# A change to a kernel

A Trainium2 kernel in raw Bass. Each change is traced through the code before it is run; then its result is given, and at the end why.

## The inputs

From the reference program:

~~~python
D_MODEL = 1024
BATCH = 1
SEQ = 256
DEPTH = 2
GRID_W = 64
CTX_LEN = 256
N_MOD = 9
NA_HEADS = 8
HEAD_DIM = 64
NA_WIDTH = NA_HEADS * HEAD_DIM
NA_KH = 8
NA_KW = 16
POOL_GROUPS = 4
POOL_CH = 128
POOL_WIDTH = POOL_GROUPS * POOL_CH
POOL_WINDOWS = (2, 4, 8, 16)
MIX_WIDTH = NA_WIDTH + POOL_WIDTH
IN_WIDTH = 3 * NA_WIDTH + POOL_WIDTH
D_FF = 2816
ROPE_THETA = 10000.0
ROPE_PAIRS = HEAD_DIM // 4
RMS_EPS = 1e-6
NEG_INF = -1e30
N_MIXERS = 2
N_ATTN_LAYERS = (DEPTH + 1) // 2
N_MLSTM_LAYERS = DEPTH // 2
DIL_CONFIGS = ((128, 1), (512, 4), (2048, 16))
N_GROUPS = len(DIL_CONFIGS)
ATTN_HEADS = 8
ATTN_HEAD_DIM = 128
ATTN_WIDTH = ATTN_HEADS * ATTN_HEAD_DIM
ATTN_IN_WIDTH = N_GROUPS * 3 * ATTN_WIDTH
ROT_DIM = ATTN_HEAD_DIM // 4
ROPE_THETA_2 = 500000.0
BLOCK = 128
MLSTM_HEADS = 8
MLSTM_QK_DIM = D_MODEL // 2 // MLSTM_HEADS
MLSTM_V_DIM = D_MODEL // MLSTM_HEADS
QK_WIDTH = MLSTM_HEADS * MLSTM_QK_DIM
MLSTM_CHUNK = 64
CONV_WIDTH = 4
_drawn_inputs = setup_inputs
def setup_inputs(seed=0):
    out = dict(first_inputs(seed))
    for name, value in second_inputs(seed + 1).items():
        if name != "x":
            out[name + "_2"] = value
    return out
def setup_inputs(seed=0):
    import zlib
    import numpy as np
    out = dict(_drawn_inputs(seed))
    spreads = {}
    factors = {'na_rpb': 8.0,
     'attn_norm_2': 2.963,
     'mlstm_conv_b_2': 26.423,
     'mlstm_ig_bias_2': 64.0,
     'mlstm_norm_2': 3.299,
     'mlstm_fg_bias_2': 43.776,
     'mlstm_head_gain_2': 5.546}
    for name, (base, spread) in spreads.items():
        noise = np.random.default_rng([zlib.crc32(name.encode()), seed]).standard_normal(out[name].shape)
        drawn = base * np.exp(spread * noise) if base else spread * noise
        out[name] = jnp.asarray(drawn.astype(out[name].dtype))
    for name, factor in factors.items():
        out[name] = (out[name] * factor).astype(out[name].dtype)
    return out
~~~

## The kernel

This version passes the check below. Parts that the changes do not touch are left out, as marked.

~~~python
from contextlib import ExitStack
import numpy as np
import concourse.bass as bass
from concourse import mybir
F32 = mybir.dt.float32
F32R = mybir.dt.float32r
I32 = mybir.dt.int32
ALU = mybir.AluOpType
ACT = mybir.ActivationFunctionType
AX = mybir.AxisListType.X
D = 1024
DFF = 2816
# ... lines 13 to 15 left out
RAW = 2
FIRST = 7
# ... lines 18 to 35 left out
class Steps:
    def __init__(self, sem, by=1):
        self.sem, self.by, self.n, self.table, self.known = sem, by, 0, {}, False
    def up(self, *names):
        self.n += self.by
        for name in names:
            assert self.table.get(name, self.n) == self.n and (self.known or name not in self.table), (name, self.n)
            self.table[name] = self.n
        return self.sem, self.by
    def at(self, name):
        return self.sem, self.table[name] if self.known else 1
class Waits:
    def __init__(self, e):
        self.e, self.had = e, {}
    def wait_ge(self, sem, value):
        if self.had.get(sem.name, 0) < value:
            self.had[sem.name] = value
            self.e.wait_ge(sem, value)
class Dry:
    def then_inc(self, sem, by):
        return self
# ... lines 57 to 63 left out
        self.queue, self.of, self.before = [(b, None) for b in range(NP)], {}, {}
    def take(self, fill):
        self.of[fill], self.before[fill] = self.queue.pop(0)
# ... lines 67 to 69 left out
class Feed:
    def __init__(self, units, order):
        self.units, self.order = units, order
# ... lines 73 to 77 left out
        self.next, self.count, self.through = 0, 0, set()
        self.until = 8
        self.sums, self.picked, self.summed, self.ticks = 0, 0, [], 0
    def unit(self):
# ... lines 82 to 115 left out
    def every(self):
# ... lines 117 to 132 left out
SIDE = {(0, 0): [(0, 2), (0, 3), (0, 4), (0, 5)], (0, 1): [(0, 8), (1, 0), (1, 1), (1, 2)], (1, 0): [(1, 5), (1, 6)]}
SIDE_DOWN = {(0, 0): [(0, 6), (0, 7)], (0, 1): [(1, 3), (1, 4)], (1, 0): [(1, 7), (1, 8)]}
WARM = {("F00", 0): 8, ("F11", 0): 12, ("AT", 0): 8, ("AT", 1): 5, ("G0", 1): 6, ("ML", 1): 6, ("G1", 1): 6}
FOLDED = (0, 0)
SIDE_AT, SIDE_DOWN_AT = range(2, NF // 2 - 1), range(2, NF // 2 - 3)
def streams(l, v):
    return 1 if l and v >= 5 else 2
def weight_stream(a):
# ... lines 141 to 173 left out
    def push_gu(w, key=None):
        us = units_of(("gu", w))
        side = side_of(SIDE.get(key, []), SIDE_AT)
# ... lines 177 to 181 left out
    def push_down(w, key=None):
        side = side_of(SIDE_DOWN.get(key, []), SIDE_DOWN_AT)
# ... lines 184 to 200 left out
    at = {"att": len(stream)}
# ... lines 202 to 220 left out
def build(nc, a, out):
    with ExitStack() as ctx:
        def sb(name, shape, dt=F32):
            return ctx.enter_context(nc.sbuf_tensor(name, shape, dt))
        def sem(name):
            return ctx.enter_context(nc.semaphore(name))
        units, order, first_of = weight_stream(a)
# ... lines 228 to 232 left out
        SHORT = (Hcut[:, 0, :, 0:256], Hcut[:, 0, :, 256:512])
# ... lines 234 to 251 left out
        rope2 = sb("rope2", [128, 2, 2, 32])
        arena = sb("arena", [128, AR])
# ... lines 254 to 264 stand in the diff
            v = arena[:, off:off + n]
            if len(dims) == 2:
                v = v.rearrange("p (a b) -> p a b", a=dims[0])
            elif len(dims) == 3:
                v = v.rearrange("p (a b c) -> p a b c", a=dims[0], b=dims[1])
            return v
# ... lines 271 to 280 left out
        HS = [hs[:, i, :] for i in range(2)]
# ... lines 282 to 289 left out
        S = [at(U0 + 8192, 512), at(U0 + 8704, 512)]
# ... lines 291 to 349 left out
        kind_of = [u[3] for u in units]
        nth, cuts, acc_of = {}, [], {}
        for n, u in enumerate(units):
            if u[3] == "cut":
                nth[n] = len(cuts)
                cuts.append(n)
            if u[3] == "side" and u[4][3] == 0:
# ... lines 357 to 360 left out
        def slot(n):
            k, m = units[n][1:3]
            return (first[n] if n < FIRST else raw[(n - FIRST) % RAW])[:, 0:k * m]
        def kslot(n):
            return slot(n).rearrange("p (k m) -> p k m", k=units[n][1])
        def hi_of(n):
            k, m = units[n][1:3]
            return whi[nth[n] % CUT][:, 0:k * m]
# ... lines 369 to 376 stand in the diff
        def mods_there(w, Q, i):
            k, n = PRE[Q]
            if isinstance(k, int):
                m = 6 * k + n // 3 * 2
# ... lines 381 to 387 stand in the diff
            return [(2 * hp + z, qt) for hp, qt in pairs(l) for z in range(2)]
# ... lines 389 to 396 left out
        def tensor_program(e):
            w, feed, ring = Waits(e), Feed(units, order), Ring()
# ... lines 399 to 409 left out
                return e.matmul(b[:, 256:512], L[1], SHORT[0][:, k, :], start=False, stop=stop)
# ... lines 411 to 419 stand in the diff
                    pass
            def plain(l, v, h):
                fill = ("row", l, v, h)
                b = bank(fill)
# ... lines 424 to 431 stand in the diff
                        i.then_inc(*T.up(("unit", n), fill))
                        ring.full(fill)
                    else:
                        i.then_inc(*T.up(("unit", n)))
# ... lines 436 to 445 left out
            def mod_steps(todo):
                for what, l, v, h in todo:
                    if what == "pick":
# ... lines 449 to 455 left out
                        w.wait_ge(*V.at(("side", l, v, h)))
# ... lines 457 to 476 left out
            def ready(Q, t, kt, b):
                if kt == 0 and Q != "F00":
                    warm(b, WARM.get((Q, t), 0))
                if kt % 4 == 0:
                    w.wait_ge(*V.at(("hlo", Q, t, kt // 4)))
            def begin(Q, chunk, more=None):
                todo = {"F00": ["t0", "gate 0", "t1", "up 0", "t2", 1, "t3", 2, 3]}.get(
                    Q, [0, "t2", 1, "t3", 2, 3] if PRE_TILES[Q] == 4 else [0, "t1", 1])
                for what in todo:
                    if isinstance(what, int):
                        chunk(what)
                    elif what in ("gate 0", "up 0"):
# ... lines 489 to 493 left out
            def gate_up(P, N):
# ... lines 495 to 497 left out
                def part(t, u):
# ... lines 499 to 504 left out
                    if u not in got:
# ... lines 506 to 511 stand in the diff
                                (xhi[:, k, 128 * t:128 * t + 128], xlo[:, k, 128 * t:128 * t + 128]),
                                (hi[:, k, :], lo[:, k, :]), k == 0, k == 7)
                    names = ([f] if g else []) + ([("unit", n)] if t == nt - 1 else [])
# ... lines 515 to 548 left out
                for j in range(J, NF // 2):
                    fills = [(g, P, j, s) for g in "gu" for s in range(2)]
                    bs = {f: bank(f) for f in fills}
                    for g in "gu":
                        n, (hi, lo) = unit(8, 256)
# ... lines 554 to 559 stand in the diff
                                else:
                                    i = mm3(bs[f][:, 0:N], L, (Hhi[:, k, 0:N], Hlo[:, k, 0:N]), k == 0, k == 7)
                            if s == 1:
                                i.then_inc(*T.up(f, ("unit", n)))
# ... lines 564 to 570 left out
                                back(J - 1, p)
                assert len(feed.summed) < 2
# ... lines 573 to 580 stand in the diff
                                k == 0, k == nk - 1)
                    return i
                for j in range(nk // 2 - U):
# ... lines 584 to 590 stand in the diff
                turns = {} if Q is None else {(2, 0 if U == 3 else 1): 0, (3, 0 if U == 3 else 1): 1} if nt == 4 else \
                    {(1, U - 1 if P in GATED else 0): 0}
                got = {}
                for t in range(nt):
                    for u in range(U):
                        if t == 0:
# ... lines 597 to 603 stand in the diff
                        if u == U - 1:
                            for h in range(2):
# ... lines 606 to 617 left out
            def project_tile(Q, name, t, last):
                b, (xhi, xlo) = bank((*name, t)), tokens(Q)
# ... lines 620 to 625 stand in the diff
                    if kt == 3 and last:
                        i.then_inc(*T.up(("unit", n)))
                        through()
                i.then_inc(*T.up((*name, t), *[("unit", n)] if last else []))
# ... lines 630 to 633 left out
            def project(name, tts, flush):
                bs = {t: bank((*name, t)) for t in tts}
                for u in range(2):
                    n, (hi, lo) = unit(4, 512)
# ... lines 638 to 643 stand in the diff
                            i.then_inc(*T.up((*name, t), ("unit", n))) if u else i.then_inc(*T.up(("unit", n)))
                        elif u:
# ... lines 646 to 652 left out
            def mixer(l):
# ... lines 654 to 656 left out
                def flush():
                    for g, t in later:
                        b = bank(("tt", l, g, t))
                        w.wait_ge(*(G.at(("z", l, g, t)) if t < 2 else A.at(("z", l, g, t))))
# ... lines 661 to 689 left out
                def values(j):
                    hp, qt = steps[j]
                    if qt % 2 == 0:
                        return
                    s, f = qt // 2, ("pv", l, hp, qt // 2)
                    b = bank(f)
                    w.wait_ge(*A.at(("pt", l, 2 * j + 1)))
                    kb = range(4) if s == 0 else range(2, 4)
                    for k in kb:
                        for z in range(2):
                            h = 2 * hp + z
                            i = e.matmul(b[64 * z:64 * z + 64, 0:256], VX[:, k, 64 * h:64 * h + 64],
                                         probs_of(l, hp, s, z)[:, k - kb[0], :], start=k == kb[0], stop=k == 3)
                    i.then_inc(*T.up(f))
                    ring.full(f)
# ... lines 705 to 728 left out
                def u_part(p):
                    t, kt = p // 8, p % 8
                    if kt == 0:
                        banks[t] = bank(("pj", l, 3, t))
# ... lines 733 to 738 stand in the diff
                        ring.full(("pj", l, 3, t))
                        i.then_inc(*T.up(("pj", l, 3, t), *[("unit", n)] if t == last else []))
                    elif kt == 3 and t == last:
                        i.then_inc(*T.up(("unit", n)))
                    if t == last and kt % 4 == 3:
                        through()
                def step(j):
# ... lines 746 to 751 left out
                    if 0 <= j - 3 < len(steps):
                        values(j - 3)
# ... lines 754 to 775 left out
            def attention():
# ... lines 777 to 814 left out
                def values(half, h):
                    pt, f = P3[h], ("av", half, h)
                    b = bank(f)
                    w.wait_ge(*A.at(("ar", half, 2 * h + 1, 2)))
                    w.wait_ge(*A.at(("v3", half, 2, 1)))
                    for g in range(3):
                        e.matmul(b[:, 0:256], V3[g][:, 0, 128 * h:128 * h + 128], pt[:, g, 0:256], start=g == 0,
                                 stop=False)
                        i = e.matmul(b[:, 128:256], V3[g][:, 1, 128 * h:128 * h + 128], pt[:, g, 256:384],
                                     start=False, stop=g == 2)
                    i.then_inc(*T.up(f))
                    ring.full(f)
                def step(half, i):
# ... lines 828 to 831 left out
                    if half == 0 and i >= 5 and i % 2:
                        values(half, (i - 5) // 2)
                def project(half, g, t, step):
                    bs = [bank(("ap", half, g, t, i)) for i in range(2)]
                    for u in range(2):
                        n, (hi, lo) = unit(4, 512)
# ... lines 838 to 843 stand in the diff
                            if u:
# ... lines 845 to 871 left out
                def left(k, t):
                    if k == 2 and t == 0:
                        for h in range(4):
                            values(1, h)
# ... lines 876 to 878 left out
            def mlstm():
                def vo(j, slot, order):
                    start, got = feed.count, {}
                    bs = [bank(("vo", j, t)) for t in range(2)]
                    for i, (u, t) in enumerate(order):
                        if u not in got:
                            got[u] = unit(4, 512, u - (feed.count - start))
# ... lines 886 to 891 stand in the diff
                                    (hi[:, k, :], lo[:, k, :]), kt == 0, kt == 7)
                        names = [("unit", n), ("vo_rows", j, u)] if t else []
# ... lines 894 to 900 left out
                        slot(i)
# ... lines 902 to 936 left out
                def slot(i):
                    for h in DW_AT[i]:
                        weights(h)
                    for h in MO_AT[i]:
                        outs(h)
                    for h in MT_AT[i]:
                        turned_scores(h)
                    for h in MS_AT[i]:
                        scored(h)
                    if i == 10:
                        head_turn(0)
# ... lines 948 to 951 left out
                vo(0, second_tile, [(0, 0), (1, 0), (0, 1), (1, 1)])
# ... lines 953 to 958 stand in the diff
                ring.full("gates")
                through()
                for j in range(4):
                    n, (hi, lo) = unit(8, 256)
# ... lines 963 to 968 stand in the diff
                            i.then_inc(*T.up(("qk", j, s), ("unit", n)))
# ... lines 970 to 1018 left out
            feed.until = len(units)
# ... lines 1020 to 1033 left out
        def scalar_program(e):
            w, feed = Waits(e), Feed(units, order)
# ... lines 1036 to 1045 stand in the diff
            def mod_steps(todo):
                for what, l, v, h in todo:
                    if what == "pick":
                        advance()
            def vector_row(l, v, h, f):
                w.wait_ge(*T.at(f))
                e.activation(mrow[0:2, 512 * h:512 * h + 512], bk(f)[0:2, :], ACT.Copy).then_inc(
# ... lines 1053 to 1069 left out
            def x_squares(P, t):
                if P == "first":
                    w.wait_ge(*LD["x" if t < 2 else "c"].at("xc"))
                else:
                    for h in range(2):
                        w.wait_ge(*(G if h == 0 and P in GATED else V).at(("x", P, t, h)))
# ... lines 1076 to 1084 left out
            def scaled(P, t):
                if P != "G1":
# ... lines 1087 to 1093 stand in the diff
            def turned(Q, i):
# ... lines 1095 to 1105 left out
                for hb in range(2):
# ... lines 1107 to 1109 left out
                    e.activation(tokens(Q)[0][:, 4 * hb:4 * hb + 4, 128 * i:128 * i + 128],
                                 TQ[(2 * i + hb) % 4].rearrange("p (k t) -> p k t", k=4), ACT.Copy).then_inc(
# ... lines 1112 to 1137 left out
            def part(P, N, k):
                if k >= NF:
                    return
                hi = HS[0] if k == 0 and N == 512 else acts(N, k)[0]
# ... lines 1142 to 1149 left out
                e.activation(hi, at(ACT_AT, NF, N)[:, k, :], ACT.Copy).then_inc(*A.up(("phi", P, k)))
# ... lines 1151 to 1216 left out
            def mixer(l):
# ... lines 1218 to 1220 left out
                def flush():
                    for g, t in later:
                        f = ("tt", l, g, t)
                        w.wait_ge(*T.at(f))
                        e.activation((QT, KT)[g][:, :, 128 * t:128 * t + 128], bk(f).rearrange("p (k t) -> p k t", k=4),
                                     ACT.Copy, scale=0.125 if g == 0 else 1.0).then_inc(*A.up(f, ("free", f)))
                    later.clear()
                def evac(g, t):
                    f = ("pj", l, g, t)
                    if g < 2 and t >= 2:
# ... lines 1231 to 1233 left out
                        e.activation(ZQ[t], bk(f), ACT.Copy).then_inc(*A.up(("z", l, g, t), ("free", f)))
                    elif g >= 2:
                        w.wait_ge(*T.at(f))
                        e.activation((VX if g == 2 else UU)[:, t, :], bk(f), ACT.Copy).then_inc(*A.up(f, ("free", f)))
# ... lines 1238 to 1256 left out
                def divide(n):
                    if by_scalar(l, *items[n]):
                        z = SR[n % 6][:, 0:512 if items[n][1] < 2 else 256]
                        w.wait_ge(*V.at(("rd", l, n)))
                        e.activation(z, z, ACT.Copy, scale=sm(item(n) + 3)).then_inc(*A.up(("p", l, n)))
                def turns(n):
# ... lines 1263 to 1275 left out
                    e.activation(probs_of(l, hp, s, h % 2)[:, :, 128 * (qt % 2):128 * (qt % 2) + 128],
                                 bk(f)[:, 0:128 * nb].rearrange("p (k t) -> p k t", k=nb),
                                 ACT.Copy).then_inc(*A.up(f, ("free", f)))
                def values(j):
                    hp, qt = steps[j]
                    if qt % 2:
                        s = qt // 2
                        f, o = ("pv", l, hp, s), 256 * s
                        w.wait_ge(*T.at(f))
                        if early(hp, s):
                            w.wait_ge(*T.at(("sc", l, 7)))
                            e.activation(QT[:, 0, 256:512], bk(f)[:, 0:256], ACT.Copy).then_inc(
                                *A.up(("pv", l), ("free", f)))
                        else:
                            w.wait_ge(*T.at(("pj", l, 3, 2 * s + 1)))
                            e.activation(Hhi[:, hp, o:o + 256], bk(f)[:, 0:256], ACT.Copy).then_inc(
                                *A.up(("vhi", l, hp, s)))
                def early(hp, s):
                    return l == 0 and (hp, s) == (0, 1)
                def pool_in(g):
# ... lines 1296 to 1300 left out
                    e.activation(KT[:, g % 2, 0:N], bk(f)[:, 0:N], ACT.Copy).then_inc(*A.up(f, ("free", f)))
                def pool_out(g):
# ... lines 1303 to 1305 left out
                    e.activation(Hhi[:, 4 + g, 0:N], bk(f)[:, 0:N], ACT.Copy, scale=vec[:, o:o + 1]).then_inc(
                        *A.up(("yhi", l, g)))
                def u_part(p):
                    t, kt = p // 8, p % 8
                    if t == tts[3][-1] and kt % 4 == 3:
                        through()
                def step(j):
# ... lines 1313 to 1322 left out
                    if l == 0 and j == EARLY:
                        w.wait_ge(*T.at(("pj", l, 3, 3)))
                        w.wait_ge(*A.at(("pv", l)))
                        e.activation(Hhi[:, 0, 256:512], QT[:, 0, 256:512], ACT.Copy).then_inc(*A.up(("vhi", l, 0, 1)))
# ... lines 1327 to 1344 left out
            def attention():
# ... lines 1346 to 1357 left out
                def evac(half, g, t, i):
                    f = ("ap", half, g, t, i)
                    w.wait_ge(*T.at(f))
                    if t < 2:
# ... lines 1362 to 1364 left out
                        e.activation(XN[i][:, 0:512], bk(f), ACT.Copy).then_inc(*A.up(f, ("free", f)))
                    else:
                        if half:
                            w.wait_ge(*T.at(("av", 0, 3)))
                        e.activation(V3[g][:, i, :], bk(f), ACT.Copy).then_inc(*A.up(("v3", half, g, i), ("free", f)))
# ... lines 1370 to 1376 left out
                def turns(half, n):
# ... lines 1378 to 1381 left out
                    for gs in ((0, 1, 2),) if qt == 0 else ((0, 1), (2,)):
# ... lines 1383 to 1386 left out
                        e.activation(o, bk(f)[:, 0:m * len(gs)].rearrange("p (g t) -> p g t", g=len(gs)),
                                     ACT.Copy).then_inc(*A.up(f, ("free", f)))
                def values(half, h):
                    f = ("av", half, h)
                    w.wait_ge(*T.at(f))
                    e.activation(INNER[0][:, 4 * half + h], bk(f)[:, 0:256], ACT.Copy).then_inc(
                        *A.up(("o3hi", half, h)))
# ... lines 1394 to 1429 left out
            def mlstm():
                def vo(j, slot, order):
                    for i, (u, t) in enumerate(order):
                        if t:
                            through()
                        if u:
                            w.wait_ge(*T.at(("vo", j, t)))
                            e.activation((VM if j < 2 else OG)[:, t, 512 * (j % 2):512 * (j % 2) + 512],
                                         bk(("vo", j, t)), ACT.Copy if j < 2 else ACT.Sigmoid).then_inc(
# ... lines 1439 to 1449 left out
                def turned_scores(h):
# ... lines 1451 to 1453 left out
                    e.activation(ST[h % 3], bk(("mt", h))[:, 0:384], ACT.Copy).then_inc(
# ... lines 1455 to 1462 left out
                def evac(j, s):
# ... lines 1464 to 1469 left out
                    e.activation(XP[s][:, 3:259], bk(f)[:, 0:256], ACT.Copy).then_inc(*A.up(("xp", j, s)))
# ... lines 1471 to 1479 left out
                def head_parts(hb):
# ... lines 1481 to 1489 left out
                    for t in range(2):
                        w.wait_ge(*(A if t else V).at(("ev", "HO", t, hb)))
                        e.activation(SHORT[0][:, 4 * hb:4 * hb + 4, 128 * t:128 * t + 128],
                                     tq[t].rearrange("p (k t) -> p k t", k=4), ACT.Copy).then_inc(
                            *A.up(("hhi", "HO", t, hb)))
                def slot(i):
                    for h in DW_AT[i]:
                        weights(h)
                    for h in MO_AT[i]:
                        outs(h)
                    for h in MT_AT[i]:
                        turned_scores(h)
                    if i == 8:
                        heads_root(0)
                    if i == 10:
                        head_parts(0)
# ... lines 1506 to 1509 left out
                e.activation(GS[0:16, :], bk("gates")[0:16, 0:256], ACT.Copy).then_inc(
# ... lines 1511 to 1583 left out
        def vector_program(e):
            w, feed = Waits(e), Feed(units, order)
            sums_user = []
            def wait_all(names):
                for s, name in names:
                    w.wait_ge(*s.at(name))
# ... lines 1590 to 1598 stand in the diff
                q, ns = acc_of[l, v, h], streams(l, v)
                a_, a2 = SUMS[q % RING]
                if u == 0:
                    w.wait_ge(*A.at("sc"))
                    wait_all(sums_user)
# ... lines 1604 to 1611 stand in the diff
                        if u + k == 0:
                            i = e.tensor_scalar(o, kslot(n)[:, k, :], c, None, ALU.mult)
                        else:
# ... lines 1615 to 1626 stand in the diff
                        *V.up(("half", l, v, h)))
                    w.wait_ge(*V.at(("half", l, v, h)))
                    e.tensor_tensor(a_[64:128, :], a2[0:64, :], a2[64:128, :], ALU.add).then_inc(
                        *V.up(("side", l, v, h)))
# ... lines 1631 to 1633 left out
            def vector_columns(l, v, f, k0, k1):
                m, b0, nk = 6 * l + v // 3 * 2 + v % 3, VEC["b_mod"] + 72 * l + 8 * v, k1 - k0
                ns = streams(l, v)
                bT = vec[:, b0 + k0:b0 + k1].unsqueeze(2).to_broadcast([128, nk, ns])
                if f[0] == "col":
                    pv = pcol[:, k0 // 4, :, 0:ns]
# ... lines 1640 to 1643 left out
                if v % 3 == 0:
                    e.tensor_tensor(mods[:, m, k0:k1, 0:ns], pv, bT, ALU.add).then_inc(
# ... lines 1646 to 1677 left out
            def y_added(P, t):
# ... lines 1679 to 1689 left out
                for h in range(2):
                    q, f = XN[h][:, 512 * (t % 2):512 * (t % 2) + 512], ("y", P, t, h)
                    if t >= 2:
                        w.wait_ge(*(G if h == 0 else V).at(("x", P, t - 2, h)))
# ... lines 1694 to 1697 left out
            def scales(P, t):
                o = stat(P, t) + 6
                w.wait_ge(*A.at(("xq", P, t)))
                e.reciprocal(sm(o + 5), sm(o + 3)).then_inc(*V.up(("xr", P, t)))
# ... lines 1702 to 1708 stand in the diff
            def turned(Q, i):
                gain, shift = gain_of(Q, i)
# ... lines 1711 to 1726 left out
            def lows(Q, i):
                xhi, xlo = tokens(Q)
                for hb in range(2):
                    hi = xhi[:, 4 * hb:4 * hb + 4, 128 * i:128 * i + 128]
                    w.wait_ge(*A.at(("hhi", Q, i, hb)))
                    e.tensor_tensor(xlo[:, 4 * hb:4 * hb + 4, 128 * i:128 * i + 128],
                                    TQ[(2 * i + hb) % 4].rearrange("p (k t) -> p k t", k=4), hi.bitcast(F32),
                                    ALU.subtract).then_inc(*V.up(("hlo", Q, i, hb)))
            def boundary(P, Q):
# ... lines 1736 to 1748 left out
                def lo(t):
# ... lines 1750 to 1764 left out
            def part(P, N, k):
                if k >= NF:
                    return
                hi, lo = acts(N, k)
                if k == 0 and N == 512:
                    hi, lo = HS
                w.wait_ge(*A.at(("phi", P, k)))
                e.tensor_tensor(lo, at(ACT_AT, NF, N)[:, k, :], hi.bitcast(F32), ALU.subtract).then_inc(
# ... lines 1773 to 1860 left out
            def mixer(l):
                n_items = 32 if l == 0 else 16
                tts = [[0, 1, 2, 3] if l == 0 or g in (1, 2) else [0, 1] for g in range(4)]
                def evac(g, t):
# ... lines 1865 to 1868 left out
                    if g:
                        w.wait_ge(*G.at(("z", l, 0, t)))
# ... lines 1871 to 1919 left out
                def values(j):
                    hp, qt = steps[j]
                    if qt % 2 and not (l == 0 and (hp, qt // 2) == (0, 1)):
                        f, o = ("pv", l, hp, qt // 2), 256 * (qt // 2)
                        w.wait_ge(*A.at(("vhi", l, hp, qt // 2)))
                        e.tensor_tensor(Hlo[:, hp, o:o + 256], bk(f)[:, 0:256],
                                        Hhi[:, hp, o:o + 256].bitcast(F32), ALU.subtract).then_inc(
                            *V.up(("vlo", l, hp, qt // 2), ("free", f)))
                def pool_out(g):
                    f, N, o = ("py", l, g), 512 if l == 0 else 256, VEC["pool_scale"] + 4 * l + g
                    w.wait_ge(*A.at(("yhi", l, g)))
                    e.scalar_tensor_tensor(out=Hlo[:, 4 + g, 0:N], in0=bk(f)[:, 0:N], scalar=vec[:, o:o + 1],
                                           in1=Hhi[:, 4 + g, 0:N].bitcast(F32), op0=ALU.mult,
                                           op1=ALU.subtract).then_inc(*V.up(("ylo", l, g), ("free", f)))
# ... lines 1934 to 1936 left out
                def step(j):
# ... lines 1938 to 1946 left out
                    if l == 0 and j == EARLY:
                        w.wait_ge(*A.at(("vhi", l, 0, 1)))
                        e.tensor_tensor(Hlo[:, 0, 256:512], QT[:, 0, 256:512], Hhi[:, 0, 256:512].bitcast(F32),
                                        ALU.subtract).then_inc(*V.up(("vlo", l, 0, 1)))
# ... lines 1951 to 1963 left out
            def attention():
# ... lines 1965 to 2014 left out
                def values(half, h):
                    f, hh = ("av", half, h), 4 * half + h
                    w.wait_ge(*A.at(("o3hi", half, h)))
                    e.tensor_tensor(INNER[1][:, hh], bk(f)[:, 0:256], INNER[0][:, hh].bitcast(F32),
                                    ALU.subtract).then_inc(*V.up(("o3lo", half, h), ("free", f)))
# ... lines 2020 to 2047 left out
            def mlstm():
# ... lines 2049 to 2065 left out
                def gate_end():
# ... lines 2067 to 2079 left out
                    e.tensor_tensor(LF, MF, LN, ALU.subtract).then_inc(*V.up("lf"))
# ... lines 2081 to 2097 left out
                    e.tensor_scalar(d[:, 0:128], cs("after"), lf(0), None, ALU.mult).then_inc(*V.up(("r0", h)))
                    e.tensor_scalar(d[:, 128:256], cs("ones"), lf(1), None, ALU.mult).then_inc(*V.up(("r1", h)))
                    e.tensor_scalar(d[:, 256:384], cs("after"), lf(1), None, ALU.mult).then_inc(*V.up(("r2", h)))
# ... lines 2101 to 2167 left out
                def head_parts(hb):
# ... lines 2169 to 2174 left out
                    for t in range(2):
                        hi = SHORT[0][:, 4 * hb:4 * hb + 4, 128 * t:128 * t + 128]
                        w.wait_ge(*A.at(("hhi", "HO", t, hb)))
                        e.tensor_tensor(SHORT[1][:, 4 * hb:4 * hb + 4, 128 * t:128 * t + 128], tq[t], hi.bitcast(F32),
                                        ALU.subtract).then_inc(*V.up(("hlo", "HO", t, hb)))
                def slot(i):
                    if i < 2:
                        for h in ROWS_AT[3 + i]:
                            rows_of(h)
                    for h in DW_AT[i]:
                        weights(h)
                    for h in MO_AT[i]:
                        outs(h)
                    for h in MS_AT[i]:
                        scored(h)
                    if i == 8:
                        heads_root(0)
                    if i == 9:
                        gated(0)
                    if i == 10:
                        head_parts(0)
# ... lines 2196 to 2319 left out
        def gpsimd_program(e):
            w = Waits(e)
            def summed_over_partitions(l, v):
                for h in range(2):
                    q, ns = acc_of[l, v, h], streams(l, v)
                    w.wait_ge(*V.at(("side", l, v, h)))
# ... lines 2326 to 2329 left out
                    w.wait_ge(*G.at(("total", l, v, h, ns - 1)))
                    t = at(MROW + 1024 * (q % RING), 2, 512)
                    e.dma_start(prow[q:q + 1, 0:ns, :], t[0:1, 0:ns, :]).then_inc(*LD["row"].up((l, v, h)))
# ... lines 2333 to 2345 left out
            def gate_spread(l, v, gates_free):
                w.wait_ge(*LD["grow"].at((l, v)))
                for s, name in enumerate(gates_free):
                    w.wait_ge(*V.at(name))
                    e.dma_start(GR[s], bass.AP(grow[l, v].tensor, s * D, [[0, 128], [1, D]])).then_inc(
                        *LD[f"g{s}"].up((l, v)))
# ... lines 2352 to 2386 left out
            for t in range(2):
# ... lines 2388 to 2398 stand in the diff
            gate_store(0, 5)
            mixer(0)
            w.wait_ge(*T.at(("pv", 0, 3, 1)))
            gate_spread(0, 5, [("upd", "F00", 1, 1), ("upd", "F00", 3, 1)])
# ... lines 2403 to 2405 left out
            gate_spread(0, 8, [("upd", "M0", 1, 1), ("upd", "M0", 3, 1)])
# ... lines 2407 to 2410 left out
            gate_spread(1, 2, [("upd", "F01", 1, 1), ("upd", "F01", 3, 1)])
# ... lines 2412 to 2416 left out
            gate_spread(1, 5, [("upd", "F10", 1, 1)])
            mixer(1)
            post("M1")
            gate_spread(1, 8, [("upd", "M1", 1, 1)])
            post("F11")
# ... lines 2422 to 2436 stand in the diff
            o, m = CST["rope"][0], CST["pool_c"][0]
            e.dma_start(cst[:, 0:o], a["cst"][:, 0:o]).then_inc(*LD["cst"].up("cst"))
            for n in range(4, FIRST + RAW - 1):
                fetch(n)
            e.dma_start(X[:, :, :], a["x"].rearrange("o (t p) d -> p (o t) d", p=128)).then_inc(*LD["x"].up("xc"))
            fetch(FIRST + RAW - 1)
            fetch(FIRST + RAW)
            e.dma_start(C, a["ctx"].rearrange("o (t p) d -> p (o t) d", p=128)).then_inc(*LD["c"].up("xc"))
            e.dma_start(cst[:, o:m], a["cst"][:, o:m]).then_inc(*LD["rest"].up("rest"))
            for n in range(FIRST + RAW + 1, len(units)):
                if n == first_of["att"] + CUT + RAW:
# ... lines 2448 to 2450 left out
                if n == first_of["mlstm"] + 2 + RAW:
# ... lines 2452 to 2472 left out
        def _(e):
            sync_program(e)
        @block.tensor
        def _(e):
            tensor_program(e)
        @block.vector
        def _(e):
            vector_program(e)
        @block.scalar
        def _(e):
            scalar_program(e)
        @block.gpsimd
        def _(e):
            gpsimd_program(e)
def tables():
# ... lines 2488 to 2505 left out
    def window(n, w):
        q = np.arange(n)
        lo, hi = np.clip(q - w // 2, 0, n), np.clip(q - w // 2 + w, 0, n)
# ... lines 2509 to 2540 left out
def lay_out(inputs):
# ... lines 2542 to 2544 left out
    parts = [x["c"], x["c_ctx"], x["norm_g"], x["b_mod"], x["pool_scale"], x["attn_norm_2"], x["mlstm_norm_2"],
# ... lines 2546 to 2564 left out
~~~

## The check

Each version is built for the chip and then run in the instruction-level simulator with its race detector on. The run must end, and the outputs must be finite and agree with the reference within bounds. A version can fail by a data race, a semaphore race, a deadlock, NaN or inf, wrong values, a read of memory that it has not written, or a refusal by the build. The simulator fills memory that was never written with NaN and refuses most reads of bytes that still belong to an earlier tile. The race detector takes semaphore waits and drains, with what follows from them, as order. Queue order serves between TensorE's matmuls and transposes, except in the row-tile case below; on another engine it does not order a compute instruction's write after an earlier compute instruction's read, whatever the distance. It also counts as data races, when nothing orders them, two engines on one PSUM bank and 32-partition quadrant, reads included; two matmuls from different row tiles of one tiling mode into one bank and quadrant; and two Pool instructions in which different Q7 cores both read or both write the same 16 partitions, the cores being counted from each operand's start partition. A wait on an engine's compute instruction covers its earlier compute instructions. Most reads of SBUF or PSUM bytes last written under another tensor's name are refused, padding included.

## Change 1, to the kernel above

~~~diff
--- before.py
+++ after.py
@@ -254,11 +254,11 @@
         ps = [ctx.enter_context(nc.psum_tensor(f"ps{i}", [128, 512], F32))[:, :] for i in range(NP)]
         T, A, V, G = [Steps(sem(n)) for n in ("matmul_done", "scalar_done", "vector_done", "pool_done")]
         first_landed = [Steps(sem(f"first_landed{i}"), 16) for i in range(FIRST)]
-        raw_landed = [Steps(sem(f"raw_landed{i}"), 16) for i in range(RAW)]
+        raw_landed = [[Steps(sem(f"raw_landed{i}_{h}"), 16) for h in range(2)] for i in range(RAW)]
         LD = {n: Steps(sem(f"{n}_landed"), 16) for n in (
             "vec", "cst", "rest", "x", "c", "pos", "rpb", "grow", "g0", "g1", "bb", "pc", "wp", "ca", "gb", "fn",
             "row", "col", "out")}
-        every = [T, A, V, G, *first_landed, *raw_landed, *LD.values()]
+        every = [T, A, V, G, *first_landed, *[s for pair in raw_landed for s in pair], *LD.values()]
         def at(off, *dims):
             n = int(np.prod(dims))
             assert off + n <= AR, (off, n)
@@ -369,8 +369,11 @@
         def lo_of(n):
             k, m = units[n][1:3]
             return wlo[nth[n] % CUT][:, 0:k * m]
-        def landed(n):
-            return first_landed[n] if n < FIRST else raw_landed[(n - FIRST) % RAW]
+        def half_of(n, h):
+            k, m = units[n][1:3]
+            return slice(k // 2 * m * h, k // 2 * m * (h + 1))
+        def landed(n, h):
+            return first_landed[n] if n < FIRST else raw_landed[(n - FIRST) % RAW][h]
         bank_of = {}
         def bk(fill):
             return ps[bank_of.get(fill, 0)]
@@ -381,7 +384,7 @@
                 w.wait_ge(*V.at(("mods", m, 1)))
                 w.wait_ge(*V.at(("mods", m + 1, 1)))
             if i < 2 and Q == "F00":
-                w.wait_ge(*V.at(("took", 4)))
+                w.wait_ge(*V.at(("took", 4, 1)))
         def pairs(l):
             return [(hp, qt) for hp in range(4) for qt in ((0, 2, 1, 3) if l == 0 else (0, 1))]
         def items_of(l):
@@ -411,9 +414,12 @@
             def unit(k, m, ahead=0):
                 n = feed.order[feed.count + ahead]
                 assert units[n][1:3] == (k, m), (n, units[n][1:3], k, m)
-                w.wait_ge(*V.at(("lo", n)))
+                w.wait_ge(*V.at(("lo", n, 0)))
                 v = lambda t: t.rearrange("p (k m) -> p k m", k=k)
                 return n, (v(hi_of(n)), v(lo_of(n)))
+            def rows(n, k):
+                if k == units[n][1] // 2:
+                    w.wait_ge(*V.at(("lo", n, 1)))
             def through():
                 feed.use()
                 for _ in feed.due():
@@ -424,8 +430,9 @@
                 for u in range(2):
                     n = feed.unit()
                     assert kind_of[n] == "plain"
-                    w.wait_ge(*landed(n).at(n))
                     for k in range(4):
+                        if k % 2 == 0:
+                            w.wait_ge(*landed(n, k // 2).at(n))
                         i = e.matmul(b[0:2, :], sc32[:, 4 * u + k, :], kslot(n)[:, k, :], start=u + k == 0,
                                      stop=u + k == 4)
                     if u == 1:
@@ -506,6 +513,7 @@
                         got[u] = unit(8, 256, u - (feed.count - start))
                     n, (hi, lo) = got[u]
                     for k in range(8):
+                        rows(n, k)
                         if u == 0:
                             ready(P, t, k, bk(f))
                         i = mm3(bk(f)[:, 256 * g:256 * g + 256],
@@ -554,6 +562,7 @@
                         for s in range(2):
                             f = (g, P, j, s)
                             for k in range(8):
+                                rows(n, k)
                                 L = (hi[:, k, 128 * s:128 * s + 128], lo[:, k, 128 * s:128 * s + 128])
                                 if N == 256:
                                     i = mm3_wide(bs[f], L, k, k == 0, k == 7)
@@ -573,8 +582,9 @@
             def out_product(P, nk, left, Q):
                 nt, U = TILES[P], TAIL[P]
                 bs = {(t, h): bank(("y", P, t, h)) for t in range(nt) for h in range(2)}
-                def products(k, t, unit_of):
+                def products(k, t, n, unit_of):
                     L, (hi, lo) = left(k, t), unit_of
+                    rows(n, k % 2)
                     for h in range(2):
                         i = mm3(bs[t, h], (L[0][:, 128 * t:128 * t + 128], L[1][:, 128 * t:128 * t + 128]),
                                 (hi[:, k % 2, 512 * h:512 * h + 512], lo[:, k % 2, 512 * h:512 * h + 512]),
@@ -584,7 +594,7 @@
                     n, parts = unit(2, D)
                     for k in (2 * j, 2 * j + 1):
                         for t in range(nt):
-                            i = products(k, t, parts)
+                            i = products(k, t, n, parts)
                         i.then_inc(*T.up(("k", P, k), *[("unit", n)] if k % 2 else []))
                     through()
                     mod_steps(feed.tick())
@@ -597,7 +607,7 @@
                             got[u] = unit(2, D, u)
                         n, parts = got[u]
                         for k in range(nk - 2 * U + 2 * u, nk - 2 * U + 2 * u + 2):
-                            i = products(k, t, parts)
+                            i = products(k, t, n, parts)
                         names = ([("unit", n)] if t == nt - 1 else []) + ([("y", P, t)] if u == U - 1 else [])
                         if names:
                             i.then_inc(*T.up(*names))
@@ -620,6 +630,7 @@
                 for kt in range(8):
                     if kt % 4 == 0:
                         n, (hi, lo) = unit(4, 512, kt // 4 - (feed.count - first_unit[0]))
+                    rows(n, kt % 4)
                     ready(Q, t, kt, b)
                     i = mm3(b, (xhi[:, kt, 128 * t:128 * t + 128], xlo[:, kt, 128 * t:128 * t + 128]),
                             (hi[:, kt % 4, :], lo[:, kt % 4, :]), kt == 0, kt == 7)
@@ -638,6 +649,7 @@
                     for t in tts:
                         for k in range(4):
                             kt = 4 * u + k
+                            rows(n, k)
                             i = mm3(bs[t], (Hhi[:, kt, 128 * t:128 * t + 128], Hlo[:, kt, 128 * t:128 * t + 128]),
                                     (hi[:, k, :], lo[:, k, :]), kt == 0, kt == 7)
                         if t == tts[-1]:
@@ -733,6 +745,7 @@
                     if kt // 4 not in got:
                         got[kt // 4] = unit(4, 512, kt // 4 - (feed.count - start))
                     n, (hi, lo) = got[kt // 4]
+                    rows(n, kt % 4)
                     i = mm3(banks[t], (Hhi[:, kt, 128 * t:128 * t + 128], Hlo[:, kt, 128 * t:128 * t + 128]),
                             (hi[:, kt % 4, :], lo[:, kt % 4, :]), kt == 0, kt == 7)
                     if kt == 7:
@@ -838,6 +851,7 @@
                         for i in range(2):
                             for k in range(4):
                                 kt = 4 * u + k
+                                rows(n, k)
                                 c = mm3(bs[i], (SHORT[0][:, kt, 128 * i:128 * i + 128], SHORT[1][:, kt, 128 * i:128 * i + 128]),
                                         (hi[:, k, :], lo[:, k, :]), kt == 0, kt == 7)
                             names = [("unit", n)] if i else []
@@ -886,6 +900,7 @@
                         n, (hi, lo) = got[u]
                         for k in range(4):
                             kt = 4 * u + k
+                            rows(n, k)
                             if j == 0:
                                 ready("ML", t, kt, bs[t])
                             c = mm3(bs[t], (SHORT[0][:, kt, 128 * t:128 * t + 128], SHORT[1][:, kt, 128 * t:128 * t + 128]),
@@ -953,6 +968,7 @@
                 n, (hi, lo) = unit(8, 16)
                 b = bank("gates")
                 for k in range(8):
+                    rows(n, k)
                     i = mm3(b[0:16, 0:256], (hi[:, k, :], lo[:, k, :]), (SHORT[0][:, k], SHORT[1][:, k]), k == 0,
                             k == 7)
                 i.then_inc(*T.up("gates", ("unit", n)))
@@ -963,6 +979,7 @@
                     for s in range(2):
                         b = bank(("qk", j, s))
                         for k in range(8):
+                            rows(n, k)
                             i = mm3(b[:, 0:256], (hi[:, k, 128 * s:128 * s + 128], lo[:, k, 128 * s:128 * s + 128]),
                                     (SHORT[0][:, k], SHORT[1][:, k]), k == 0, k == 7)
                         if s == 1:
@@ -1036,10 +1053,12 @@
             def advance():
                 for n in feed.due():
                     if kind_of[n] == "cut":
-                        w.wait_ge(*landed(n).at(n))
                         if nth[n] >= CUT:
                             w.wait_ge(*T.at(("unit", cuts[nth[n] - CUT])))
-                        e.activation(hi_of(n), slot(n), ACT.Copy).then_inc(*A.up(("hi", n)))
+                        for h in range(2):
+                            z = half_of(n, h)
+                            w.wait_ge(*landed(n, h).at(n))
+                            e.activation(hi_of(n)[:, z], slot(n)[:, z], ACT.Copy).then_inc(*A.up(("hi", n, h)))
             def through():
                 feed.use()
                 advance()
@@ -1087,7 +1106,7 @@
                     o = stat(P, t) + 11
                     w.wait_ge(*V.at(("xr", P, t)))
                     if P == "first":
-                        w.wait_ge(*V.at(("took", 0)))
+                        w.wait_ge(*V.at(("took", 0, 1)))
                         w.wait_ge(*T.at(("unit", 1)))
                     e.activation(XS[t][:, 512:D], xt[t][:, 512:D], ACT.Copy, scale=sm(o)).then_inc(
                         *A.up(("xs", NEXT[P], t, 1)))
@@ -1590,9 +1609,11 @@
             def advance():
                 for n in feed.due():
                     if kind_of[n] == "cut":
-                        w.wait_ge(*A.at(("hi", n)))
-                        e.tensor_tensor(lo_of(n), slot(n), hi_of(n).bitcast(F32), ALU.subtract).then_inc(
-                            *V.up(("lo", n)))
+                        for h in range(2):
+                            z = half_of(n, h)
+                            w.wait_ge(*A.at(("hi", n, h)))
+                            e.tensor_tensor(lo_of(n)[:, z], slot(n)[:, z], hi_of(n)[:, z].bitcast(F32),
+                                            ALU.subtract).then_inc(*V.up(("lo", n, h)))
                     elif kind_of[n] == "side":
                         side_sum(n, *units[n][4])
             def side_sum(n, l, v, h, u):
@@ -1604,8 +1625,9 @@
                     if q >= RING:
                         p = acc_prev[q - RING]
                         w.wait_ge(*(T.at(("pick", *p)) if p[0:2] == FOLDED else LD["row"].at(p)))
-                w.wait_ge(*landed(n).at(n))
                 for k in range(4):
+                    if k % 2 == 0:
+                        w.wait_ge(*landed(n, k // 2).at(n))
                     for s in range(ns):
                         o, c = (a_, a2)[s], sc32[:, 4 * u + k, s:s + 1]
                         name = ("sum", l, v, h, 4 * u + k, s)
@@ -1615,12 +1637,14 @@
                             w.wait_ge(*V.at(("sum", l, v, h, 4 * u + k - 1, s)))
                             i = e.scalar_tensor_tensor(out=o, in0=kslot(n)[:, k, :], scalar=c, in1=o, op0=ALU.mult,
                                                        op1=ALU.add)
-                        if (k, s) != (3, ns - 1):
+                        if (k, s) == (1, ns - 1):
+                            i.then_inc(*V.up(name, ("took", n, 0)))
+                        elif (k, s) != (3, ns - 1):
                             i.then_inc(*V.up(name))
                         elif u and (l, v) != FOLDED:
-                            i.then_inc(*V.up(name, ("took", n), ("side", l, v, h)))
+                            i.then_inc(*V.up(name, ("took", n, 1), ("side", l, v, h)))
                         else:
-                            i.then_inc(*V.up(name, ("took", n)))
+                            i.then_inc(*V.up(name, ("took", n, 1)))
                 if u and (l, v) == FOLDED:
                     w.wait_ge(*V.at(("sum", l, v, h, 7, 1)))
                     e.tensor_tensor(a_[0:64, :], a_[0:64, :], a_[64:128, :], ALU.add).then_inc(
@@ -1702,7 +1726,7 @@
                 if P != "G1":
                     w.wait_ge(*V.at(("xr", P, t)))
                     if P == "first":
-                        w.wait_ge(*V.at(("took", 0)))
+                        w.wait_ge(*V.at(("took", 0, 1)))
                         w.wait_ge(*T.at(("unit", 1)))
                     e.tensor_scalar(XS[t][:, 0:512], xt[t][:, 0:512], sm(o + 5), None, ALU.mult).then_inc(
                         *V.up(("xs", NEXT[P], t, 0)))
@@ -2388,11 +2412,11 @@
                 e.dma_start(posi[:, t:t + 1], a["positions_2"][:, 128 * t:128 * t + 128].rearrange("o p -> p o")).then_inc(
                     *LD["pos"].up(*["pos"] if t else []))
             w.wait_ge(*LD["c"].at("xc"))
-            w.wait_ge(*landed(FIRST + RAW - 1).at(FIRST + RAW - 1))
+            w.wait_ge(*landed(FIRST + RAW - 1, 1).at(FIRST + RAW - 1))
             e.dma_start(rpbs, bass.AP(a["na_rpb"].tensor, 0, [[0, 64], [1, 7440]])).then_inc(*LD["rpb"].up("rpb"))
             summed_over_partitions(0, 2)
             gate_store(0, 2)
-            gate_spread(0, 2, [("took", 6), ("took", 6)])
+            gate_spread(0, 2, [("took", 6, 1), ("took", 6, 1)])
             for v in range(3, 8):
                 summed_over_partitions(0, v)
             post("F00")
@@ -2422,15 +2446,20 @@
         def sync_program(e):
             w = Waits(e)
             def fetch(n):
-                if n >= FIRST + RAW:
-                    p = n - RAW
-                    if kind_of[p] == "cut":
-                        w.wait_ge(*V.at(("lo", p)))
-                    elif kind_of[p] == "side":
-                        w.wait_ge(*V.at(("took", p)))
-                    else:
-                        w.wait_ge(*T.at(("unit", p)))
-                e.dma_start(kslot(n), units[n][0]).then_inc(*landed(n).up(n))
+                p, half = n - RAW, units[n][1] // 2
+                if n < FIRST:
+                    e.dma_start(kslot(n), units[n][0]).then_inc(*landed(n, 0).up(n))
+                    return
+                for h in range(2):
+                    if p >= FIRST:
+                        if kind_of[p] == "cut":
+                            w.wait_ge(*V.at(("lo", p, h if units[p][1:3] == units[n][1:3] else 1)))
+                        elif kind_of[p] == "side":
+                            w.wait_ge(*V.at(("took", p, h)))
+                        else:
+                            w.wait_ge(*T.at(("unit", p)))
+                    e.dma_start(kslot(n)[:, half * h:half * h + half, :], units[n][0][:, half * h:half * h + half, :]).then_inc(
+                        *landed(n, h).up(n))
             e.dma_start(vec[:, :], a["vec"]).then_inc(*LD["vec"].up("vec"))
             for n in range(4):
                 fetch(n)
~~~

### Trace

1. Hunks, in order.
- `raw_landed`: from one semaphore per raw slot to a pair per slot; `every` flattens the pairs.
- `half_of`, `landed(n, h)`: column slices of `slot`, `whi`, `wlo`.
- `mods_there`: `("took", 4, 1)`.
- `unit` now waits for `("lo", n, 0)`; `rows(n, k)` waits for `("lo", n, 1)` at the middle row.
- `plain`: landed wait moved into the k loop.
- `rows` added in `part`, the `j` loop of `gate_up`, `products`, `project_tile`, `project`, `u_part`, attention `project`, `vo`, gates and qk.
- Scalar `advance`: two copies per unit, with `("hi", n, h)`.
- Vector `advance` and `side_sum`: halves, with `("lo", n, h)` and `("took", n, h)`.
- `scaled` on Scalar, `scales` on Vector, and the Pool program: names gain the half index.
- `fetch`: two DMAs per unit from unit 7 on.

2. Do the halves tile each unit? `half_of` is `slice(k // 2 * m * h, k // 2 * m * (h + 1))`. For (8,256), (4,512) and (2,1024) the halves are columns 0:1024 and 1024:2048; for (8,16) they are 0:64 and 64:128. The DMA writes `kslot(n)[:, half * h:half * h + half, :]` with half = 4, 2, 1 or 4, giving the same columns. Every k is even, so nothing is left unwritten.

3. Can a DMA overwrite bytes of the slot's previous unit that are still in use? For n ≥ 9, p = n − 2 is in the same raw slot.
- Cut p, same shape: half h waits for `("lo", p, h)`. The Vector subtract that signals it has read slot half h, and it waited for `("hi", p, h)`, the Scalar read of that half. The other half may still be in use, but its bytes are disjoint.
- Cut p, other shape: half 1 is awaited for both DMAs. With p = gates (0:128) and n = (8,256), the first DMA covers all 128 columns, and `("lo", p, 1)` also covers the earlier Vector instruction. The reverse, gates after a 2048-column unit, waits for the whole unit too.
- Side p: `("took", p, 0)` is on the instruction `(k, s) == (1, ns - 1)`, the last to read rows 0 and 1, columns 0:1024. A 2048-column n puts its first half there. A gates-shaped n has both halves inside 0:128, also covered by took 0.
- Plain p: both DMAs wait for `("unit", p)`, the last matmul.
Every case is ordered.

4. Could two DMAs in flight feed one semaphore? The Trainium skill's DMA page warns that two DMAs sharing one semaphore may satisfy an intermediate count early. Trial: units 7 and 9 use `raw_landed[0]`. For unit 9 half 0, value 32 on `raw_landed0_0`, the DMA is issued after lo, took or unit of 7, whose consumers waited for 16 on that semaphore. So the earlier DMA has its full 16. Half 1 counts on `raw_landed0_1`, separate. Units 0 to 6 issue a single DMA on `first_landed[n]`, and `landed(n, 1)` returns that same object with the same value 16, so the second wait is deduplicated by `Waits`. For a mismatched cut p, `("lo", p, 1)` follows `("lo", p, 0)` on Vector, so both earlier DMAs are complete. No wait can be met by a wrong increment.

5. Does Scalar read a half before it lands? It waits `landed(n, h).at(n)` immediately before each copy. The whi reuse wait, `T.at(("unit", cuts[nth[n] - CUT]))`, now stands before both copies and so covers half 0 as well. Vector writes wlo after `("hi", n, h)`, and Scalar issued that after the T wait, so the old wlo readers are ordered through Scalar. That removes the WAR suspicion on both buffers.

6. Does every matmul wait for its half? `rows` fires at `k == units[n][1] // 2`.
- (8,256): k = 4 in `part`, the j loop and qk. The k loop ascends through 0..7, so rows 0..3 run under `("lo", n, 0)` and rows 4..7 under `("lo", n, 1)`.
- (2,1024): `rows(n, k % 2)`, middle index 1. First trip j = 0: k = 0 no wait, k = 1 waits before its h loop. In the tail, `range(nk - 2 * U + 2 * u, ...)` starts even when nk is even, and the printed `k % 2` row indexing already relies on that.
- (4,512): `kt % 4 == 2` in `project_tile` and `u_part`, and k = 2 in `project`, attention `project` and `vo`. A later `t` on the same unit repeats a wait already met.
- Gates: k = 4 before `hi[:, 4, :]`.
In `project_tile`, n is refreshed at kt = 4 before `rows(n, 0)`, and at kt = 6 the test refers to the second unit. In `products`, `left(k, t)` runs earlier and changes no n. Lines 515 to 548 are left out; no unseen consumer is assumed.

7. `plain` and `side_sum`: k = 0 waits half 0, k = 2 waits half 1. In `plain`, kslot rows 2 and 3 are read only at k = 2 and 3. In `side_sum` with ns = 2: (1,1) carries took 0 and (3,1) carries took 1; with ns = 1: (1,0) and (3,0). The condition `(k, s) != (3, ns - 1)` keeps (3, ns − 1) out of the first `elif`, so each name is raised once, as the assertion in `up` demands.

8. Can the finer waits close a cycle? Sync issues n.0 and n.1 before (n+1).0. n.1 needs only the second half of p, whose two halves each consumer handles consecutively. Between its two copies Scalar waits only for landed n.1; Vector between its two subtracts waits only for Scalar's second copy. TensorE's new middle wait needs that same Vector step, already within one `advance` call. No arrow leads back to a matmul of n, since the whi wait names a unit CUT earlier. The graph stays acyclic.

9. Renamed waits: units 0, 4 and 6 are named with half 1, so the aliases through XS, TQ and GR still follow the whole sum. On Pool, `landed(8, 1).at(8)` is 16 on `raw_landed1_1`. The DMA this wait guards writes `rpbs`, whose allocation is left out, and no printed line ties it to raw slot 1.

10. Operand legality: sliced 2-D APs into `activation` and `tensor_tensor` start at columns 64 or 1024 of fp32 data, 4-byte aligned, on all partitions from the same start as before. No space is added; the semaphore pair adds two.

11. Weighing: the riskiest new access is the DMA into half 0 while Scalar and Vector still work on half 1 of the previous unit. `w.wait_ge(*V.at(("lo", p, h if units[p][1:3] == units[n][1:3] else 1)))` closes it, with `rows` closing the matmul reads. Nothing printed stays open; the remaining risk is in omitted lines. The forecast is a pass.

Verdict before the run: it passes the check (chance of passing: 90 in 100).

### Result

The version passed the check. It also gave the right result on a Trainium2 chip.

## Why change 1 passed

A near version failed with a data race:

~~~text
RaceCondition: Single-core race (core 0)
WRITE(raw0) without proper synchronization with prior op READ(raw0) which is DVE instruction #2088, but this WRITE is only synchronized with DVE instructions through #2087. The current op is SDMA packets on HWDGE queue of SP (qSPDynamicHW) engines 0,1,2,3,4,5,6,7,8,9,10,11,12,13,14,15 (#611 on engine 0).
Prior Instruction I-18472 : DVE TensorTensor wait:S[scalar_done]>=1208 out=[dt.float32r@wlo0_set+64:[[2048, 128], [1, 64]]] in=[dt.float32@raw0_set+64:[[2048, 128], [1, 64]], dt.float32@whi0_set+64:[[2048, 128], [1, 64]]] op=AluOpType.subtract  update:S[vector_done]++1
[cut]
~~~

From that version to this one:

~~~diff
--- before.py
+++ after.py
@@ -2454,5 +2454,5 @@
                     if p >= FIRST:
                         if kind_of[p] == "cut":
-                            w.wait_ge(*V.at(("lo", p, h)))
+                            w.wait_ge(*V.at(("lo", p, h if units[p][1:3] == units[n][1:3] else 1)))
                         elif kind_of[p] == "side":
                             w.wait_ge(*V.at(("took", p, h)))
~~~

The place most likely to break is `fetch`, where a unit's first half-DMA lands in the raw slot of unit `p = n - RAW` while `p`'s second half may still be read. Half h ends where `half_of` says, which depends on the unit's own shape. For a 2048-column unit, half 0 is columns 0:1024. For the gates, `unit(8, 16)`, the halves are 0:64 and 64:128. So when a 2048-column unit follows the gates in a slot, its half-0 write covers both gate halves.

The line `h if units[p][1:3] == units[n][1:3] else 1` then waits for `("lo", p, 1)`, the second subtract. The near version waited on `("lo", p, h)`. Its message fits: the unordered read is DVE #2088, a subtract of `raw0_set+64` with 64 columns, the gates' second half, and the write was ordered only through #2087, likely the first-half subtract. The message does not name the DMA's unit; it is likely the half-0 fetch of the next unit in `raw0`.

The deciding rule comes from the code and the message: a DMA's write needs a wait covering every other engine's read of the bytes it overwrites. Equal shapes need only half h, because the halves coincide. No chip run of the near version is shown.

The trace in hindsight. The forecast was right. Step 3 decided it: with the gates at 0:128 and an (8,256) successor, "half 1 is awaited for both DMAs", the exact line that separates the two versions.

One sentence is false. Step 8 says "n.1 needs only the second half of p"; for a plain `p`, `fetch` waits `T.at(("unit", p))`, the whole unit. The no-cycle conclusion is unharmed.

Step 9 rested on left-out lines for `XS`, `TQ`, `GR` and the place of `rpbs`. The passing check settles those doubts in the simulator, and the correct chip result agrees.

To carry over. When a slot refill is split into halves with a wait per half, compare the column ranges of the old and new units: where their shapes differ, the new first half can cover bytes of the old second half, and must wait for that read too.
